# A change to a kernel

A Trainium2 kernel in raw Bass. Each change is traced through the code before it is run; then its result is given, and at the end why.

## The inputs

From the reference program:

~~~python
D_MODEL = 1024
BATCH = 1
SEQ = 512
DEPTH = 1
HEAD_DIM = 64
NSA_HEADS = 8
NSA_KV_GROUPS = 2
NSA_GROUP_SIZE = NSA_HEADS // NSA_KV_GROUPS
CMP_BLOCK = 32
CMP_STRIDE = 16
CMP_HIDDEN = 128
SEL_BLOCK = 64
SEL_TOP_N = 16
WINDOW = 512
Q_BLOCK = 128
FORCE_BONUS = 1.0e4
ROPE_THETA = 500000.0
ROPE_DIM = HEAD_DIM // 4
SGU_GROUPS = 4
SGU_CHUNK = 128
SGU_WIDTH = 512
SGU_GROUP_DIM = SGU_WIDTH // SGU_GROUPS
FFN_HIDDEN = -(-(8 * D_MODEL) // (3 * 256)) * 256
Q_WIDTH = NSA_HEADS * HEAD_DIM
KV_WIDTH = NSA_KV_GROUPS * HEAD_DIM
NSA_GATE_WIDTH = 3 * NSA_HEADS
MERGE_GATE_WIDTH = 2 * D_MODEL
IN_PROJ_WIDTH = Q_WIDTH + 6 * KV_WIDTH + NSA_GATE_WIDTH + 2 * SGU_WIDTH + MERGE_GATE_WIDTH
DEEPNORM_ALPHA = (2.0 * DEPTH) ** 0.25
DEEPNORM_BETA = (8.0 * DEPTH) ** -0.25
LN_EPS = 1e-5
NEG_INF = -1e30
kernel_name = "nsa_gmlp_hybrid_deepnorm"
~~~

The reference program's inputs, by name, type and shape:

~~~text
x: float32 [1, 512, 1024]
positions: int32 [1, 512]
w_in: float32 [1, 1024, 4376]
pe_ck: float32 [1, 32, 64]
w_ck1: float32 [1, 2048, 128]
w_ck2: float32 [1, 128, 64]
pe_cv: float32 [1, 32, 64]
w_cv1: float32 [1, 2048, 128]
w_cv2: float32 [1, 128, 64]
ln_sgu_g: float32 [1, 512]
ln_sgu_b: float32 [1, 512]
w_spatial: float32 [1, 4, 128, 128]
b_spatial: float32 [1, 4, 128]
w_branch_nsa: float32 [1, 512, 1024]
w_branch_sgu: float32 [1, 512, 1024]
w_out: float32 [1, 1024, 1024]
ln1_g: float32 [1, 1024]
ln1_b: float32 [1, 1024]
w_ffn_gate: float32 [1, 1024, 2816]
w_ffn_up: float32 [1, 1024, 2816]
w_ffn_down: float32 [1, 2816, 1024]
ln2_g: float32 [1, 1024]
ln2_b: float32 [1, 1024]
~~~

## The kernel

This version passes the check below. Parts that the changes do not touch are left out, as marked.

~~~python
def build_layer(nc, T):
    import math
    from contextlib import ExitStack
    import numpy as np
    import concourse.bass as bass
    from concourse import mybir
    fp32 = mybir.dt.float32
    f32r = mybir.dt.float32r
    i32 = mybir.dt.int32
    ALU = mybir.AluOpType
    ACT = mybir.ActivationFunctionType
    AX = mybir.AxisListType
    ds = bass.ds
    P = 128
    SEQ, D = T["x"].shape[1:]
    MT = SEQ // P
    KD = D // P
    DH = 64
    G, R = 2, 4
    PAIRS = R
    NCB = 31
    NB = 32
    STRIDE, BLOCK = 16, 32
    SG = 512
    F = T["w_ffn_gate"].shape[2]
    FT = F // P
# ... lines 27 to 37 left out
    U_Q, U_KVA, U_KVB, U_V, U_U = 0, 2, 4, 6, 8
    U_CK, U_MERGE0, U_CV, U_MERGE1 = 10, 11, 12, 13
    U_FILL0 = 14
    N_MERGE = 2 * D // 256
    U_BRANCH = U_FILL0 + N_MERGE - 2
# ... lines 43 to 48 stand in the diff
    FILL_BRANCH = (2.75, 1.75, 2.2)
    FILL_FIRST = 2
    x_d = T["x"][0].rearrange("(m p) c -> p m c", p=P)
    out_d = T["out"][0].rearrange("(m p) c -> p m c", p=P)
    w_in_d = T["w_in"][0].rearrange("(k p) n -> p k n", p=P)
# ... lines 54 to 69 left out
    with ExitStack() as ctx:
        def sb(name, shape, dt, scope=ctx):
            return scope.enter_context(nc.sbuf_tensor(name, shape, dt))
        def sem(name):
            return ctx.enter_context(nc.semaphore(name))
# ... lines 75 to 79 left out
        stage = (stage0, stage1)
        wh = sb("wh", [P, 2, 2048], f32r)
        wl = sb("wl", [P, 2, 2048], f32r)
        xh = sb("xh", [P, KD, SEQ], f32r)
        xl = sb("xl", [P, KD, SEQ], f32r)
        ath = sb("ath", [P, 4096], f32r)
        atl = sb("atl", [P, 4096], f32r)
        ident = sb("ident", [P, P], fp32)
        first = ExitStack()
# ... lines 89 to 119 left out
        pch = sb("pch", [P, P], f32r, first)
        pcl = sb("pcl", [P, P], f32r, first)
        pe_t = sb("pe_t", [P, 2, 16], fp32, first)
        w2 = sb("w2", [P, 3, DH], fp32, first)
        w2h = sb("w2h", [P, 3, DH], f32r, first)
        w2l = sb("w2l", [P, 3, DH], f32r, first)
        hidh = sb("hidh", [P, G * NB], f32r, first)
        hidl = sb("hidl", [P, G * NB], f32r, first)
        hvh = sb("hvh", [P, G, PAIRS, NB], f32r, first)
        hvl = sb("hvl", [P, G, PAIRS, NB], f32r, first)
        nmax = sb("nmax", [P, 2, G], fp32, first)
        rsum = sb("rsum", [P, 2, G], fp32, first)
        rinv = sb("rinv", [P, 2, G], fp32, first)
        vstat = sb("vstat", [P, MT, 6], fp32, first)
        vmv = sb("vmv", [P, MT, 2], fp32, first)
        vrs = sb("vrs", [P, 4, MT], fp32, first)
        first.close()
        second = ExitStack()
        hid_sg = sb("hid_sg", [P, 2, SEQ], fp32, second)
        y = sb("y", [P, MT, D], fp32, second)
        lng = sb("lng", [P, 2, D], fp32, second)
        lnb = sb("lnb", [P, 2, D], fp32, second)
# ... lines 142 to 147 stand in the diff
        second_l = sb("second_l", [P, 2048], f32r, early)
        first_h = sb("first_h", [P, 2048], f32r, early)
        first_l = sb("first_l", [P, 2048], f32r, early)
        early.close()
        fact = sb("fact", [P, FT, SEQ], fp32, second)
        second.close()
# ... lines 154 to 183 left out
        def rows_of(g):
            return slice(DH * g, DH * g + DH)
        def k_t(t, br, g):
            return att(t, 2048 + 512 * (G * br + g), 512)
        v_t = vs[:, :].rearrange("p (b m g c d) -> p b m g c d", b=2, m=MT, g=G, c=2)
        sgh = att(ath, 0, 2048).rearrange("p (k s) -> p k s", k=4)
        sgl = att(atl, 0, 2048).rearrange("p (k s) -> p k s", k=4)
# ... lines 191 to 196 stand in the diff
        PT0, O0, M0 = 2, 4, 6
        def ring(t, slot):
            return t[slot][:, :] if t is stage else t[:, slot, :]
        def w4(t, slot, n=512):
            return ring(t, slot)[:, 0:4 * n].rearrange("p (k n) -> p k n", k=4)
        def w8(t, slot):
            return ring(t, slot).rearrange("p (k n) -> p k n", k=8)
        def w2d(t, slot):
            return ring(t, slot).rearrange("p (f n) -> p f n", f=2)
        def w16(t, slot):
            return ring(t, slot).rearrange("p (j h) -> p j h", j=16)
        LATE = (96, -96)
        def arrived(u):
            if u < U_FILL0:
                return u % 2, 32 * (u // 2)
# ... lines 212 to 217 stand in the diff
        x_arrived = [sem(f"x_arrived{k}") for k in range(KD)]
        q_arrived = [sem(f"q_arrived{k}") for k in range(KD)]
        ident_ready = sem("ident_ready")
        small_arrived = sem("small_arrived")
        xt_done, xt_hi, xt_lo = sem("xt_done"), sem("xt_hi"), sem("xt_lo")
        rows_done = sem("rows_done")
        raw_act, raw_dve = sem("raw_act"), sem("raw_dve")
        pool_step, dve_step = sem("pool_step"), sem("dve_step")
# ... lines 226 to 250 left out
        st_done, st_hi, st_lo = sem("st_done"), sem("st_hi"), sem("st_lo")
        sig_ok = sem("sig_ok")
        br_done, br_prod = sem("br_done"), sem("br_prod")
        mg_ok, mg_hi, mg_lo = sem("mg_ok"), sem("mg_hi"), sem("mg_lo")
        x2_arrived, ln_arrived = sem("x2_arrived"), sem("ln_arrived")
        var_ok, sq_ok = sem("var_ok"), sem("sq_ok")
# ... lines 257 to 262 stand in the diff
        block = ctx.enter_context(nc.Block())
        STEPS = [(qt, g, pr, br) for qt in TILE_ORDER for g in range(G) for pr in range(2) for br in range(3)]
        N_STEPS = len(STEPS)
        SOFT_STEPS = [a for a in range(N_STEPS) if STEPS[a][3] < 2]
        SOFT = {a: s for s, a in enumerate(SOFT_STEPS)}
        PT_BANKS = [1 - pr if br == 2 else (qt + 2) // 2 for qt, g, pr, br in STEPS]
# ... lines 269 to 276 left out
        for v in range(N_FILL - 1):
            end = next(i for i in range(N_STEPS + 3) if fills_done(i + 1) >= 2 * v + 2)
            for quarter in range(4):
                at = end - end % 3 + 2 + 3 * (quarter // 2)
# ... lines 281 to 291 left out
        def _(sp):
            def load(u, slot, parts, lo=None):
                sp.wait_ge(w_lo, u - 1 if lo is None else lo)
                for dst, src in parts:
                    sp.dma_start(dst, src).then_inc(w_arrived[slot], 16)
# ... lines 297 to 303 left out
            for k in range(KD):
                sp.dma_start(x_sb[:, :, P * k:P * k + P], x_d[:, :, P * k:P * k + P]).then_inc(x_arrived[k], 16)
                sp.dma_start(w4(stage, k // 4)[:, k % 4, :], w_in_d[:, k, C_Q:C_Q + 512]).then_inc(q_arrived[k], 16)
# ... lines 307 to 365 left out
            for half in range(2):
                c = slice(512 * half, 512 * half + 512)
                sp.wait_ge(h_ok[half], MT + m + 1)
# ... lines 369 to 371 left out
        def _(pool):
# ... lines 373 to 407 left out
            def rotate(src, dst, heads):
# ... lines 409 to 412 left out
                pool.tensor_tensor(t[0], x1, cs, ALU.mult).then_inc(pool_step, 1)
                pool.tensor_tensor(t[1], x2, sn, ALU.mult).then_inc(pool_step, 1)
                pool.tensor_tensor(t[2], x2, cs, ALU.mult).then_inc(pool_step, 1)
                pool.tensor_tensor(t[3], x1, sn, ALU.mult).then_inc(pool_step, 1)
# ... lines 417 to 435 left out
            pool.tensor_tensor(k[..., HALF:2 * HALF], t[2], t[3], ALU.add).then_inc(roped, 1)
            pool.wait_ge(pe_ok, 1)
            for c, tok in ((0, tok_k), (1, tok_v)):
# ... lines 439 to 449 left out
                pool.tensor_tensor(flatl[:, c, :], src, flath[:, c, :].bitcast(fp32),
                                   ALU.subtract).then_inc(flat_ok, 1)
            pool.wait_ge(vln_ok, MT)
            pool.memset(vz[:, :, :, :, :].rearrange("p a b c d -> p (a b c d)").bitcast(fp32), 0.0).then_inc(vz_zero, 1)
            pool.wait_ge(w_lo, U_MERGE1 + 1)
            for br, v in ((0, kva[:, :, 3 * P:4 * P]), (1, kvb[:, :, P:2 * P])):
                for g in range(G):
                    src = v[:, :, DH * g:DH * g + DH]
                    hi = v_t[:, br, :, g, g, :]
                    step(pool.tensor_copy(hi, src))
                    pool.tensor_tensor(v_t[:, br, :, g, 1 - g, :], src, hi.bitcast(fp32),
                                       ALU.subtract).then_inc(vs_ok, 1)
            for i in range(N_STEPS + 3):
                if i - 1 in SOFT:
# ... lines 464 to 466 left out
                    pool.tensor_scalar(prob[:, a % 2, 1, 0:n], prob[:, a % 2, 1, 0:n], rinv[:, a % 2, 1:2], None,
                                       ALU.mult).then_inc(p_ok[1], 1)
                if i % 12 == 2 and 14 <= i < N_STEPS:
                    n = i // 12
                    qt = TILE_ORDER[n - 1]
# ... lines 472 to 477 stand in the diff
                came, count = arrived(u)
                act.wait_ge(w_arrived[came], count)
                act.wait_ge(w_used, u - 1)
                act.copy(wh[:, slot, 0:n], stage[came][:, 0:n]).then_inc(w_hi, 1)
            def late_split(u, slot):
                act.wait_ge(w_arrived[slot], 16 * (u - slot) + LATE[slot])
                act.wait_ge(w_used, u - 1)
                act.copy(wh[:, slot, :], stage[slot][:, :]).then_inc(w_hi, 1)
            def hi(dst, src):
                return act.copy(dst, src)
            for k in range(KD):
                act.wait_ge(xt_done, k + 1)
                hi(xh[:, k, :], ps[:, 4 + k % 4, :]).then_inc(xt_hi, 1)
                act.wait_ge(q_arrived[k], 16)
                hi(w4(wh, k // 4)[:, k % 4, :], w4(stage, k // 4)[:, k % 4, :]).then_inc(
                    quarter_hi if k % 4 < 3 else w_hi, 1)
            def take_rows(c, dst, n, m):
                act.wait_ge(rows_done, 3 * c + m + 1)
                act.copy(dst[:, m, :], ps[:, m, 0:n]).then_inc(raw_act, 1)
            def chunk(u, c, dst, n, n_next=2048, both=True):
                split(u + 2, 0, n_next)
# ... lines 499 to 508 left out
            act.copy(pe_t[:, :, :], ps[:, 7, 0:32].rearrange("p (c j) -> p c j", c=2)).then_inc(pe_ok, 1)
# ... lines 510 to 522 left out
            def operand_hi(t):
                act.wait_ge(tr_done, t + 1)
                bank = ps[:, 4 + t % 4, :]
                if t < 4:
                    for shifted in range(2):
                        for g in range(G):
                            of, to = rows_of(g), rows_of(g ^ shifted)
                            hi(k_t(ath, t - 2, g)[to, :], bank[of, :]).then_inc(op_hi, 1)
                else:
                    for h in range(2):
                        r = rows_of(h)
                        act.mul(q_t((t - 4) // 2)[r, 2 * (t % 2) + h, :], bank[r, :], -SCALE).then_inc(op_hi, 1)
# ... lines 535 to 541 left out
            hi(w2h[:, :, :], w2[:, :, :]).then_inc(w2_hi, 1)
# ... lines 543 to 549 left out
            def take_merge(f, u, second):
                if second:
                    act.wait_ge(w_used, u + 1)
# ... lines 553 to 558 left out
                act.copy(merge[:, f, :], ps[:, M0 + f % 2, :]).then_inc(merge_out, 1)
            def hidden(c, u):
                act.wait_ge(w_used, u + 1)
                act.activation(hid[:, c, :], ps[0:G * NB, 4 + c, 0:P], ACT.Silu).then_inc(hid_ok, 1)
            def hidden_hi(c):
                act.wait_ge(hid_tr, c + 1)
                src = ps[:, 2 + c, 256:256 + G * NB]
                if c == 0:
                    hi(hidh[:, :], src).then_inc(hid_hi, 1)
                else:
                    hi(hvh[:, :, :, :], each_head(src)).then_inc(hid_hi, 1)
# ... lines 570 to 574 left out
            hi(wth[:, :, :].rearrange("p g t -> p (g t)"), ps[:, 5, :]).then_inc(wt_hi, 1)
# ... lines 576 to 586 left out
            hi(oth[:, :, :], v_raw).then_inc(vh_ok, 1)
            act.wait_ge(sct_done, 1)
            act.copy(sct[:, 0, :], ps[:, 0, :]).then_inc(sct_out[0], 1)
# ... lines 590 to 593 left out
            for j in range(PAIRS):
                for g in range(G):
                    r = slice(NB * j, NB * j + NB)
                    hi(vz[r, g, j, g, :], ps[r, 3, DH * g:DH * g + DH]).then_inc(cmp_hi, 1)
# ... lines 598 to 614 left out
            for i in range(N_STEPS + 3):
                if 2 <= i < N_STEPS + 2:
# ... lines 617 to 620 left out
                    for b in range(PT_BANKS[a]):
                        act.wait_ge(pt_done, PT_BEFORE[a] + b + 1)
                        w = min(512, n - 512 * b)
                        if STEPS[a][3] == 2:
                            hi(pch[:, :], ps[:, PT0, 0:P]).then_inc(pt_hi, 1)
                        else:
                            hi(pth[:, 512 * b:512 * b + w], ps[:, PT0 + b, 0:w]).then_inc(pt_hi, 1)
# ... lines 628 to 641 left out
                for u, quarter in QUARTERS[i]:
                    if quarter == 0:
                        act.wait_ge(w_arrived[0], arrived(u)[1])
                        act.wait_ge(w_used, u - 1)
                    part = slice(512 * quarter, 512 * quarter + 512)
                    last = act.copy(wh[:, u % 2, part], stage[0][:, part])
                    last.then_inc(quarter_hi if quarter < 3 else w_hi, 1)
            for k in range(4):
                act.wait_ge(st_done, k + 1)
                hi(sgh[:, k, :], ps[:, 4 + k, :]).then_inc(st_hi, 1)
# ... lines 652 to 656 left out
            with act.Fori(0, 2) as c:
                late_split(2 * c + U_BRANCH + 2, 0)
                for f in range(4):
                    act.wait_ge(mg_ok, 4 * c + f + 1)
                    act.copy(xh[:, ds(4 * c + f, 1), :], merge[:, ds(4 * c + f, 1), :]).then_inc(mg_hi, 1)
                late_split(2 * c + U_BRANCH + 3, 1)
            def split_to(dst, u, slot, used):
                act.wait_ge(w_arrived[slot], arrived(u)[1])
                act.wait_ge(w_used, used)
                act.copy(dst, stage[slot][:, :]).then_inc(w_hi, 1)
            late_split(U_OUT + 2, 0)
            late_split(U_OUT + 3, 1)
            split_to(first_h[:, :], U_FFN, 0, U_BRANCH)
# ... lines 670 to 673 left out
            def ht_hi_of(m):
                act.wait_ge(ht_done, m + 1)
                hi(hth[:, :, P * m:P * m + P],
                   ps[:, 4 + 2 * (m % 2):6 + 2 * (m % 2), :].rearrange("p b (k t) -> p (b k) t", k=4)).then_inc(ht_hi, 1)
            root(0)
            split_to(second_h[:, :], U_FFN + 1, 1, U_BRANCH)
            root(1)
# ... lines 681 to 690 stand in the diff
                        act.wait_ge(ffn_half, 2 * i + 1)
# ... lines 692 to 707 stand in the diff
                    tiles_hi(2 * i + b + 2, b)
            late_split(U_DOWN + N_DOWN - 3, 0)
            tiles_hi(N_DOWN - 3, 0)
            split_to(late_h, U_DOWN + N_DOWN - 2, 1, U_DOWN)
            tiles_hi(N_DOWN - 2, 2)
            tiles_hi(N_DOWN - 1, 3)
            split_to(wh[:, 1, :], U_DOWN + N_DOWN - 1, 0, U_DOWN + N_DOWN - 3)
# ... lines 715 to 717 left out
        def _(dve):
            step = Steps(dve, dve_step)
            def split(u, slot, n=2048):
                dve.wait_ge(w_hi, u + 1)
                dve.tensor_tensor(wl[:, slot, 0:n], stage[slot][:, 0:n], wh[:, slot, 0:n].bitcast(fp32),
                                  ALU.subtract).then_inc(w_lo, 1)
            def fill_split(u):
                dve.wait_ge(w_hi, u + 1)
                dve.tensor_tensor(wl[:, u % 2, :], stage[0][:, :], wh[:, u % 2, :].bitcast(fp32),
                                  ALU.subtract).then_inc(w_lo, 1)
            def lo(dst, src, h):
                return dve.tensor_tensor(dst, src, h.bitcast(fp32), ALU.subtract)
            for k in range(KD):
                dve.wait_ge(xt_hi, k + 1)
                lo(xl[:, k, :], ps[:, 4 + k % 4, :], xh[:, k, :]).then_inc(xt_lo, 1)
                if k % 4 < 3:
                    dve.wait_ge(quarter_hi, 3 * (k // 4) + k % 4 + 1)
                else:
                    dve.wait_ge(w_hi, k // 4 + 1)
                lo(w4(wl, k // 4)[:, k % 4, :], w4(stage, k // 4)[:, k % 4, :], w4(wh, k // 4)[:, k % 4, :]).then_inc(
                    quarter_lo if k % 4 < 3 else w_lo, 1)
            def chunk(u, c, dst, n, n_next=2048, both=True):
# ... lines 740 to 742 left out
                dve.wait_ge(w_used, u + 2)
# ... lines 744 to 755 left out
            def operand_lo(t):
                bank = ps[:, 4 + t % 4, :]
                if t < 4:
                    dve.wait_ge(op_hi, 4 * (t - 1))
                    for shifted in range(2):
                        for g in range(G):
                            of, to = rows_of(g), rows_of(g ^ shifted)
                            lo(k_t(atl, t - 2, g)[to, :], bank[of, :], k_t(ath, t - 2, g)[of, :]).then_inc(op_lo, 1)
                else:
                    for h in range(2):
# ... lines 766 to 768 left out
                        dve.scalar_tensor_tensor(out=q[other, :], in0=bank[r, :], scalar=-SCALE,
                                                 in1=q[r, :].bitcast(fp32), op0=ALU.mult,
                                                 op1=ALU.subtract).then_inc(op_lo, 1)
# ... lines 772 to 778 left out
            lo(w2l[:, :, :], w2[:, :, :], w2h[:, :, :]).then_inc(w2_lo, 1)
# ... lines 780 to 782 left out
            dve.wait_ge(w_used, U_U + 2)
# ... lines 784 to 789 left out
            dve.tensor_scalar(vrs[:, 0, :], vmv[:, :, 1], EPS, None, ALU.add).then_inc(vsq_in, 1)
            def normalise_v():
# ... lines 792 to 797 left out
                for m in range(MT):
                    step(dve.scalar_tensor_tensor(out=v_raw[:, m, :], in0=v_raw[:, m, :], scalar=vmv[:, m, 0:1],
                                                  in1=ln_g[:, :], op0=ALU.subtract, op1=ALU.mult))
                    dve.scalar_tensor_tensor(out=v_raw[:, m, :], in0=v_raw[:, m, :], scalar=vrs[:, 3, m:m + 1],
                                             in1=ln_b[:, :], op0=ALU.mult, op1=ALU.add).then_inc(vln_ok, 1)
            def hidden_lo(c):
                dve.wait_ge(hid_hi, c + 1)
                src = ps[:, 2 + c, 256:256 + G * NB]
                if c == 0:
                    lo(hidl[:, :], src, hidh[:, :]).then_inc(hid_lo, 1)
                else:
                    lo(hvl[:, :, :, :], each_head(src), hvh[:, :, :, :]).then_inc(hid_lo, 1)
# ... lines 810 to 814 left out
            for g in range(G):
                dve.wait_ge(cmp_hi, G)
                dve.scalar_tensor_tensor(
                    out=kz_diag[1][g],
                    in0=ps[:, 2, NB * g:NB * g + NB].rearrange("p (k n) -> p k n", k=1).broadcast_to([P, PAIRS, NB]),
                    scalar=-1.0, in1=kz_diag[0][g].bitcast(fp32), op0=ALU.mult, op1=ALU.subtract).then_inc(cmp_lo, 1)
# ... lines 821 to 823 left out
            lo(otl[:, :, :], v_raw, oth[:, :, :]).then_inc(vl_ok, 1)
# ... lines 825 to 828 left out
            for j in range(PAIRS):
                for g in range(G):
                    r = slice(NB * j, NB * j + NB)
                    dve.wait_ge(cmp_hi, G + G * (j + 1))
                    lo(vz[r, g, j, 1 - g, :], ps[r, 3, DH * g:DH * g + DH], vz[r, g, j, g, :]).then_inc(cmp_lo, 1)
# ... lines 834 to 843 left out
            dve.tensor_tensor(rows, rows, per_row(cmax), ALU.subtract).then_inc(sc_max, 1)
            dve.wait_ge(gelu_ok, 2)
            for gs in range(4):
                dve.wait_ge(mix_done, gs + 1)
                uv = u_raw[:, :, P * gs:P * gs + P]
                dve.scalar_tensor_tensor(out=uv, in0=ps[:, 2 + gs, :].rearrange("p (n c) -> p n c", n=MT),
                                         scalar=bsp[:, gs:gs + 1], in1=uv, op0=ALU.add,
                                         op1=ALU.mult).then_inc(sgu_ok, 1)
            def weigh_cmp(part):
# ... lines 853 to 862 left out
                else:
                    dve.tensor_tensor(rows, rows, per_row(csum_f), ALU.mult).then_inc(pcmp_ok, 1)
            def norm_prob(i):
# ... lines 866 to 870 left out
                dve.tensor_tensor(rinv[:, a % 2, :], rinv[:, a % 2, :], gates[:, qt, g, 2 * pr:2 * pr + 2, 1 + br],
                                  ALU.mult).then_inc(rinv_ok, 1)
                dve.wait_ge(rinv_ok, a + 1)
                dve.tensor_scalar(prob[:, a % 2, 0, 0:n], prob[:, a % 2, 0, 0:n], rinv[:, a % 2, 0:1],
                                  None, ALU.mult).then_inc(p_ok[0], 1)
            def lo_prob(a):
                n = 2 * P * (STEPS[a][0] + 1)
                for b in range(PT_BANKS[a]):
                    dve.wait_ge(pt_hi, PT_BEFORE[a] + b + 1)
                    part = slice(512 * b, min(512 * b + 512, n))
                    if STEPS[a][3] == 2:
                        lo(pcl[:, :], ps[:, PT0, 0:P], pch[:, :]).then_inc(pt_lo, 1)
                    else:
                        lo(ptl[:, part], ps[:, PT0 + b, 0:part.stop - part.start], pth[:, part]).then_inc(pt_lo, 1)
            def first_fill(part):
                u, cols = U_FILL0 + 1, slice(*((0, 512), (512, 1024), (1024, 2048))[part])
                dve.wait_ge(w_hi, u + 1)
                last = lo(wl[:, u % 2, cols], stage[0][:, cols], wh[:, u % 2, cols])
                if part == 2:
                    last.then_inc(w_lo, 1)
            def lo_quarter(u, quarter):
                if quarter < 3:
                    dve.wait_ge(quarter_hi, 6 + 3 * (u - U_FILL0 - 2) + quarter + 1)
                else:
                    dve.wait_ge(w_hi, u + 1)
                part = slice(512 * quarter, 512 * quarter + 512)
                last = lo(wl[:, u % 2, part], stage[0][:, part], wh[:, u % 2, part])
                if quarter == 3:
                    last.then_inc(w_lo, 1)
            for i in range(N_STEPS + 3):
# ... lines 901 to 919 left out
                if i >= 5 and i % 3 == 2:
# ... lines 921 to 926 left out
                    if qt == TILE_ORDER[-1]:
                        dve.wait_ge(o_top, w + 1)
                        dve.tensor_tensor(otl[r, 2 * pr:2 * pr + 2, P * qt:P * qt + P], otop[r, 2 * pr:2 * pr + 2, :],
                                          obot[r, 2 * pr:2 * pr + 2, :], ALU.add).then_inc(o_end, 1)
# ... lines 931 to 934 left out
            for k in range(4):
                dve.wait_ge(st_hi, k + 1)
                lo(sgl[:, k, :], ps[:, 4 + k, :], sgh[:, k, :]).then_inc(st_lo, 1)
            split(U_BRANCH + 1, 1)
            with dve.Fori(0, 2) as c:
                dve.wait_ge(sig_ok, 2 * c + 2)
                for f in range(4):
                    if f < 3:
                        dve.wait_ge(br_done, 6 * c + f + 1)
                    else:
                        dve.wait_ge(w_used, 2 * c + U_BRANCH + 1)
                    gt = merge[:, ds(4 * c + f, 1), :]
                    dve.tensor_tensor(gt, gt, ps[:, f:f + 1, :], ALU.mult).then_inc(br_prod, 1)
                split(2 * c + U_BRANCH + 2, 0)
                for f in range(4):
                    if f < 3:
                        dve.wait_ge(br_done, 6 * c + 3 + f + 1)
                    else:
                        dve.wait_ge(w_used, 2 * c + U_BRANCH + 2)
                    gn, gt = merge[:, ds(4 * c + f, 1), :], merge[:, ds(4 * c + f + 8, 1), :]
                    dve.tensor_tensor(gt, gt, ps[:, 4 + f:5 + f, :], ALU.mult).then_inc(br_prod, 1)
                    dve.wait_ge(br_prod, 8 * c + 4 + f + 1)
                    dve.tensor_tensor(gn, gn, gt, ALU.add).then_inc(mg_ok, 1)
                    dve.wait_ge(mg_hi, 4 * c + f + 1)
                    dve.tensor_tensor(xl[:, ds(4 * c + f, 1), :], gn, xh[:, ds(4 * c + f, 1), :].bitcast(fp32),
                                      ALU.subtract).then_inc(mg_lo, 1)
                split(2 * c + U_BRANCH + 3, 1)
            def split_to(dst, src_h, u, slot):
                dve.wait_ge(w_hi, u + 1)
                lo(dst, stage[slot][:, :], src_h).then_inc(w_lo, 1)
# ... lines 965 to 970 left out
            def variance(m, groups=None):
                groups = stat[:, m, :, :] if groups is None else groups
                step(dve.bn_aggr(mv[:, m, :], groups.rearrange("p a b -> p (a b)")))
                dve.tensor_scalar(nrm[:, m, 0:1], mv[:, m, 1:2], EPS, None, ALU.add).then_inc(var_ok, 1)
            def norm(k):
# ... lines 976 to 996 left out
                for half in range(2):
                    c = slice(512 * half, 512 * half + 512)
                    dve.scalar_tensor_tensor(out=y[:, m, c], in0=y[:, m, c], scalar=t, in1=lnb[:, ln, c],
                                             op0=ALU.mult, op1=ALU.add).then_inc(h_ok[half], 1)
            def ht_lo_of(m):
                dve.wait_ge(ht_hi, m + 1)
                lo(htl[:, :, P * m:P * m + P],
                   ps[:, 4 + 2 * (m % 2):6 + 2 * (m % 2), :].rearrange("p b (k t) -> p (b k) t", k=4),
                   hth[:, :, P * m:P * m + P]).then_inc(ht_lo, 1)
            dve.wait_ge(x2_arrived, 16)
            split(U_OUT + 2, 0)
            for m in range(MT):
                if m < 3:
                    dve.wait_ge(rows_done, 15 + m + 1)
                else:
                    dve.wait_ge(w_used, U_OUT + 2)
# ... lines 1013 to 1015 left out
            split(U_OUT + 3, 1)
            split_to(first_l[:, :], first_h[:, :], U_FFN, 0)
            dve.wait_ge(ln_arrived, 64)
            for m in range(MT):
                if m < 3:
                    dve.wait_ge(rows_done, 18 + m + 1)
                else:
                    dve.wait_ge(w_used, U_FFN)
# ... lines 1024 to 1026 left out
                variance(m)
                if m == 2:
                    split_to(second_l[:, :], second_h[:, :], U_FFN + 1, 1)
                    ht_lo_of(1)
                norm(m)
                if m == 1:
# ... lines 1033 to 1059 stand in the diff
                    tiles_lo(2 * i + b + 2, b)
            split(U_DOWN + N_DOWN - 3, 0)
            tiles_lo(N_DOWN - 3, 0)
            split_to(late_l, late_h, U_DOWN + N_DOWN - 2, 1)
            tiles_lo(N_DOWN - 2, 2)
            tiles_lo(N_DOWN - 1, 3)
            split_to(wl[:, 1, :], wh[:, 1, :], U_DOWN + N_DOWN - 1, 0)
            for m in range(MT):
                for half in range(2):
                    dve.wait_ge(rows_out, 2 * m + half + 1)
                    step(add_rows(m, half, 2 * m + half))
                    step(moments(m, half))
# ... lines 1072 to 1074 left out
        def _(pe):
            def one_pass(i, out, sh, sl, mh, ml, start, stop):
                return pe.matmul(out, (sh, sh, sl)[i], (mh, ml, mh)[i], start=start and i == 0, stop=stop and i == 2)
            def mm3(*product):
                return [one_pass(i, *product) for i in range(3)][-1]
            def mm2(out, stationary, mh, ml, start, stop):
# ... lines 1081 to 1098 left out
            for k in range(KD):
# ... lines 1100 to 1104 left out
                else:
                    pe.wait_ge(w_lo, k // 4 + 1)
# ... lines 1107 to 1112 left out
                if k % 4 == 3:
                    last.then_inc(w_used, 1)
            def tokens(u, lh, ll, n, before, after=None):
                for kh in range(2):
                    pe.wait_ge(w_lo, u + kh + 1)
                    before(kh, None)
                    for m in range(MT):
# ... lines 1120 to 1127 left out
                        if m == MT - 1:
                            last.then_inc(w_used, 1)
# ... lines 1130 to 1164 left out
            def merge_piece(u, piece, f):
                half, k = piece // KD, piece % KD
                if piece == 0:
                    pe.wait_ge(w_lo, u + 1)
# ... lines 1169 to 1173 left out
                if k == KD - 1:
                    last.then_inc(w_used if half else merge_half, 1)
            def compress(c, u):
                pe.wait_ge(w_lo, u + 1)
                pe.wait_ge(flat_ok, c + 1)
                for j in range(16):
                    cols = slice(G * NB * j, G * NB * (j + 1))
                    last = mm3(ps[0:G * NB, 4 + c, 0:P], flath[:, c, cols], flatl[:, c, cols],
                               w16(wh, u % 2)[:, j, :], w16(wl, u % 2)[:, j, :], j == 0, j == 15)
                last.then_inc(w_used, 1)
# ... lines 1184 to 1196 left out
            for piece in range(2 * KD):
# ... lines 1198 to 1200 left out
                if piece == 9:
# ... lines 1202 to 1205 left out
                    mm3(ps[:, 2, 0:G * NB], k2h, k2l, hidh[:, :], hidl[:, :], True, True).then_inc(cmp_done, 1)
# ... lines 1207 to 1234 left out
            for gs in range(4):
                cols = slice(P * gs, P * gs + P)
# ... lines 1237 to 1308 left out
            with pe.Fori(0, 2) as c:
                for b, (oh, ol) in enumerate(((oth, otl), (sgh, sgl))):
                    pe.wait_ge(w_lo, 2 * c + U_BRANCH + b + 1)
# ... lines 1312 to 1321 left out
                    last.then_inc(w_used, 1)
# ... lines 1323 to 1327 left out
            def h_transposed(m):
                for h in h_ok:
                    pe.wait_ge(h, m + 1)
                if m >= 2:
                    pe.wait_ge(ht_lo, m - 1)
# ... lines 1333 to 1336 left out
            def last_rows(m, kh):
# ... lines 1338 to 1343 left out
                if m == MT - 1:
                    last.then_inc(w_used, 1)
                elif kh == 1:
                    last.then_inc(rows_done, 1)
            pe.wait_ge(w_lo, U_OUT + 3)
            last_rows(0, 0)
            last_rows(1, 0)
            pe.wait_ge(w_lo, U_OUT + 4)
# ... lines 1352 to 1359 left out
            def ffn_tile(b, f, gh, gl, tok=slice(0, SEQ)):
                for k in range(KD):
                    col = slice(P * f, P * f + P)
                    last = mm3(ps[:, 2 * b + f, tok], gh[:, k, col], gl[:, k, col], hth[:, k, tok], htl[:, k, tok],
                               k == 0, k == KD - 1)
                return last
            views = [tuple(t[:, :].rearrange("p (k n) -> p k n", k=8) for t in pair)
                     for pair in ((first_h, first_l), (second_h, second_l))]
            h_transposed_at = {(0, 1): 2, (1, 1): 3}
            pe.wait_ge(ht_lo, 2)
            for half in range(2):
                tok = slice(SEQ // 2 * half, SEQ // 2 * half + SEQ // 2)
                for b, (gh, gl) in enumerate(views):
                    if half == 0:
                        pe.wait_ge(w_lo, U_FFN + b + 1)
                        pe.wait_ge(mg_lo, KD + MT + 2 * b + 2)
                    elif b == 0:
                        pe.wait_ge(ht_lo, MT)
                    for f in range(2):
                        if half == 0 and (b, f) in h_transposed_at:
                            h_transposed(h_transposed_at[b, f])
                        last = ffn_tile(b, f, gh, gl, tok)
# ... lines 1382 to 1393 stand in the diff
                return mm3(ps[:, 2 * m + half, :], ah[:, ring, f, tok], al[:, ring, f, tok], dh[:, f, c], dl[:, f, c],
                           start, stop)
            def down_unit(j, slot, start=False):
                pe.wait_ge(w_lo, U_DOWN + 1 + j)
                pe.wait_ge(a_lo, j + 1)
                for m in ((2, 3, 0, 1) if start else range(MT)):
                    if start and m == 0:
                        pe.wait_ge(fact_ok, FT)
                    for f in range(2):
                        for half in range(2):
                            last = down(m, half, f, slot, w2d(wh, slot), w2d(wl, slot), start and f == 0, False)
                last.then_inc(w_used, 1)
            down_unit(0, 0, True)
            down_unit(1, 1)
            with pe.Fori(1, (N_DOWN - 3) // 2) as i:
                for b in range(2):
                    down_unit(2 * i + b, b)
            late = ((0, w2d(wh, 0), w2d(wl, 0)),
                    (2, late_h.rearrange("p (f n) -> p f n", f=2), late_l.rearrange("p (f n) -> p f n", f=2)),
                    (3, w2d(wh, 1), w2d(wl, 1)))
            for m in range(MT):
                order = ([(half, j) for half in range(2) for j in range(3)] if m else
                         [(half, j) for j in range(3) for half in range(2)])
                for half, j in order:
                    ring, dh, dl = late[j]
                    if m == 0 and half == 0:
                        pe.wait_ge(w_lo, U_DOWN + N_DOWN - 2 + j)
# ... lines 1421 to 1443 left out
~~~

## The check

Each version is built for the chip and then run in the instruction-level simulator with its race detector on. The run must end, and the outputs must be finite and agree with the reference within bounds. A version can fail by a data race, a semaphore race, a deadlock, NaN or inf, wrong values, a read of memory that it has not written, or a refusal by the build. The simulator fills memory that was never written with NaN and refuses most reads of bytes that still belong to an earlier tile.

## Change 1, to the kernel above

~~~diff
--- before.py
+++ after.py
@@ -43,6 +43,8 @@
     U_OUT = U_BRANCH + 4
     U_FFN = U_OUT + 4
     U_DOWN = U_FFN + FT
+    U_SEVEN = U_FFN + 4
+    N_SEVEN = FT - 4
     N_DOWN = FT // 2
     TILE_ORDER = (0, 1, 3, 2)
     FILL_SHARE = {0: 1.0, 1: 1.1, 2: 1.0, 3: 1.1, -1: 0.95}
@@ -142,6 +144,8 @@
         stat = sb("stat", [P, MT, 2, 6], fp32, second)
         mv = sb("mv", [P, MT, 2], fp32, second)
         nrm = sb("nrm", [P, MT, 5], fp32, second)
+        mix = sb("mix", [P, 4, 512], fp32, second)
+        part_sum = sb("part_sum", [P, 2, 256], fp32, second)
         early = ExitStack()
         sb("fact_before", [P, FT - 16, SEQ], fp32, early)
         second_h = sb("second_h", [P, 2048], f32r, early)
@@ -191,6 +195,18 @@
         hth = ath[:, :].rearrange("p (k s) -> p k s", k=KD)
         htl = atl[:, :].rearrange("p (k s) -> p k s", k=KD)
         late_h, late_l = ath[:, 0:2048], atl[:, 0:2048]
+        def raw_quads(b, ks, f):
+            return stage[b][:, :].rearrange("p (k n) -> p k n", k=8)[:, ks, P * f:P * f + P]
+        K0, K1, K01 = slice(0, 4), slice(4, 8), slice(0, 8)
+        def quads(t, q, count=1):
+            flat_t = t[:, :, :].rearrange("p a b -> p (a b)")
+            return flat_t[:, 512 * q:512 * (q + count)].rearrange("p (k c) -> p k c", c=P)
+        def h_quad(t, ks, half):
+            return t[:, ks, 256 * half:256 * half + 256]
+        def t_quad(t, q):
+            return t[:, 2 * q:2 * q + 2, :].rearrange("p a b -> p (a b)").rearrange("p (k c) -> p k c", c=256)
+        def t_raw_quad(q):
+            return t_quad(fact, 1 + q // 2) if q % 2 else t_quad(mix, q // 2)
         ah = xh[:, :, :].rearrange("p (r f) s -> p r f s", f=2)
         al = xl[:, :, :].rearrange("p (r f) s -> p r f s", f=2)
         ps = ctx.enter_context(nc.psum_tensor("ps", [P, 8, 512], fp32))
@@ -212,6 +228,8 @@
             if u <= U_BRANCH:
                 return 0, 32 * (U_FILL0 // 2 - 1) + 32 * (u - U_FILL0 + 1)
             return u % 2, 32 * (u // 2) + LATE[u % 2]
+        def late_count(u, slot):
+            return 16 * (u - slot) + LATE[slot]
         w_arrived = [sem("w_arrived0"), sem("w_arrived1")]
         w_hi, w_lo, w_used = sem("w_hi"), sem("w_lo"), sem("w_used")
         quarter_hi, quarter_lo = sem("quarter_hi"), sem("quarter_lo")
@@ -257,6 +275,10 @@
         h_ok = [sem("h_ok0"), sem("h_ok1")]
         ht_done, ht_hi, ht_lo = sem("ht_done"), sem("ht_hi"), sem("ht_lo")
         ffn_half, silu_ok, fact_ok = sem("ffn_half"), sem("silu_ok"), sem("fact_ok")
+        t_raw, t_hi, t_lo = sem("t_raw"), sem("t_hi"), sem("t_lo")
+        mix_s1, mix_s2, mix_s3, mix_s4 = [sem(f"mix_s{k}") for k in range(1, 5)]
+        quad_hi, quad_lo = sem("quad_hi"), sem("quad_lo")
+        prod_done, prod_copy, prod_read, sum_ok = sem("prod_done"), sem("prod_copy"), sem("prod_read"), sem("sum_ok")
         a_hi, a_lo = sem("a_hi"), sem("a_lo")
         rows_out = sem("rows_out")
         stored = sem("stored")
@@ -472,6 +494,25 @@
                     pool.wait_ge(o_top, PAIRS * n)
                     pool.tensor_tensor(otl[:, :, P * qt:P * qt + P], otop[:, :, :], obot[:, :, :],
                                        ALU.add).then_inc(o_lo, 1)
+            def mix_first(n, b, again=True):
+                pool.wait_ge(w_arrived[b], late_count(n + U_SEVEN, b))
+                if again:
+                    pool.wait_ge(quad_lo, 3 * n - 1)
+                pool.tensor_tensor(quads(mix, 0), raw_quads(b, K0, 1), raw_quads(b, K1, 1),
+                                   ALU.add).then_inc(mix_s1, 1)
+            def mix_third(n, b):
+                pool.wait_ge(mix_s4, n + 1)
+                pool.tensor_tensor(quads(mix, 3), raw_quads(b, K0, 0), raw_quads(b, K0, 1),
+                                   ALU.subtract).then_inc(mix_s3, 1)
+            pool.wait_ge(t_lo, 2)
+            mix_first(0, 0, False)
+            mix_third(0, 0)
+            mix_first(1, 1)
+            mix_third(1, 1)
+            with pool.Fori(1, N_SEVEN // 2) as j:
+                for b in range(2):
+                    mix_first(2 * j + b, b)
+                    mix_third(2 * j + b, b)
         @block.scalar
         def _(act):
             def split(u, slot, n=2048):
@@ -681,10 +722,15 @@
             ht_hi_of(0)
             ht_hi_of(1)
             root(2)
+            split_to(wh[:, 0, :], U_FFN + 2, 0, U_OUT + 3)
             ht_hi_of(2)
             root(3)
             ht_hi_of(3)
-            def ffn(i):
+            split_to(wh[:, 1, :], U_FFN + 3, 1, U_FFN)
+            def t_hi_of(k, q):
+                act.wait_ge(t_raw, k + 1)
+                hi(t_quad(xh, q), t_raw_quad(q)).then_inc(t_hi, 1)
+            def silu_rows(i):
                 u = 2 * i + U_FFN
                 for f in range(2):
                     if f == 0:
@@ -692,16 +738,75 @@
                     else:
                         act.wait_ge(w_used, u + 1)
                     act.activation(hid_sg[:, f, :], ps[:, f, :], ACT.Silu).then_inc(silu_ok, 1)
-                late_split(u + 2, 0)
-                late_split(u + 3, 1)
-                act.wait_ge(fact_ok, 2 * i + 2)
+            t_hi_of(0, 0)
+            t_hi_of(1, 2)
+            silu_rows(0)
+            t_hi_of(2, 1)
+            t_hi_of(3, 3)
+            act.wait_ge(fact_ok, 2)
+            silu_rows(1)
+            def mix_hi(n, pair):
+                act.wait_ge((mix_s2, mix_s4)[pair], n + 1)
+                if pair:
+                    act.wait_ge(mix_s3, n + 1)
+                hi(quads(wh, 2 + 2 * pair, 2), quads(mix, 2 * pair, 2)).then_inc(quad_hi, 1)
+            def raw_hi(n, b):
+                act.wait_ge(w_arrived[b], late_count(n + U_SEVEN, b))
+                hi(quads(wh, 0, 2), raw_quads(b, K01, 0)).then_inc(quad_hi, 1)
+            def last_hi(n, b):
+                act.wait_ge(w_used, n + U_SEVEN)
+                hi(quads(wh, 6), raw_quads(b, K1, 1)).then_inc(w_hi, 1)
+            def prod_out(n):
+                act.wait_ge(prod_done, 5 * n + 1)
+                act.copy(part_sum[:, 0, :], ps[:, 0, 0:256]).then_inc(prod_copy, 1)
+            def silu_sums(n, f):
+                act.wait_ge(sum_ok, 2 * n + f + 1)
+                act.activation(hid_sg[:, f, :], hid_sg[:, f, :], ACT.Silu).then_inc(silu_ok, 1)
+            def seven(n, b, begin=False, end=False):
+                if not begin:
+                    act.wait_ge(prod_read, 4 * n - 2)
+                prod_out(n)
+                if not end:
+                    act.wait_ge(prod_done, 5 * n + 2)
+                    raw_hi(n + 1, 1 - b)
+                if not end:
+                    act.wait_ge(prod_done, 5 * n + 3)
+                    mix_hi(n + 1, 0)
+                if b == 0:
+                    silu_sums(n, 0)
+                if not end:
+                    act.wait_ge(prod_done, 5 * n + 5)
+                    mix_hi(n + 1, 1)
+                    last_hi(n + 1, 1 - b)
+                if b == 0:
+                    silu_sums(n, 1)
+            act.wait_ge(w_used, U_SEVEN - 1)
+            raw_hi(0, 0)
+            mix_hi(0, 0)
+            act.wait_ge(w_used, U_SEVEN)
+            mix_hi(0, 1)
+            last_hi(0, 0)
+            seven(0, 0, begin=True)
+            seven(1, 1)
+            with act.Fori(1, N_SEVEN // 2 - 1) as j:
+                for b in range(2):
+                    seven(2 * j + b, b)
+            seven(N_SEVEN - 2, 0)
             def tiles_hi(j, slot):
                 act.copy(ah[:, slot, :, :], fact[:, ds(2 * j, 2), :]).then_inc(a_hi, 1)
-            with act.Fori(0, FT // 2 - 1) as i:
-                ffn(i)
+            n = N_SEVEN - 1
+            act.wait_ge(w_arrived[0], late_count(U_DOWN, 0))
+            act.wait_ge(prod_read, 4 * n - 2)
+            prod_out(n)
+            act.wait_ge(prod_done, 5 * n + 2)
+            hi(wh[:, 0, 0:1024], stage[0][:, 0:1024]).then_inc(quad_hi, 1)
+            act.wait_ge(prod_done, 5 * n + 3)
+            hi(wh[:, 0, 1024:2048], stage[0][:, 1024:2048]).then_inc(w_hi, 1)
+            act.wait_ge(fact_ok, FT - 2)
             tiles_hi(0, 0)
+            late_split(U_DOWN + 1, 1)
             tiles_hi(1, 1)
-            ffn(FT // 2 - 1)
+            act.wait_ge(fact_ok, FT)
             with act.Fori(0, (N_DOWN - 5) // 2) as i:
                 for b in range(2):
                     late_split(2 * i + U_DOWN + b + 2, b)
@@ -1033,27 +1138,144 @@
                     ht_lo_of(0)
             ht_lo_of(2)
             ht_lo_of(3)
-            def ffn(i):
-                u = 2 * i + U_FFN
-                split(u + 2, 0)
+            split(U_FFN + 2, 0)
+            def whole(q, ks, half):
+                step(dve.tensor_tensor(t_raw_quad(q), h_quad(hth, ks, half).bitcast(fp32),
+                                       h_quad(htl, ks, half).bitcast(fp32), ALU.add))
+            def differ(out, x, z):
+                dve.tensor_tensor(t_raw_quad(out), t_raw_quad(x), t_raw_quad(z), ALU.subtract).then_inc(t_raw, 1)
+            dve.wait_ge(ht_lo, MT)
+            whole(2, K0, 1)
+            whole(0, K0, 0)
+            differ(0, 2, 0)
+            whole(1, K1, 1)
+            differ(2, 1, 2)
+            dve.wait_ge(t_raw, 2)
+            differ(1, 1, 0)
+            whole(3, K1, 0)
+            dve.wait_ge(t_raw, 3)
+            differ(3, 3, 1)
+            def rows_of_fact(i):
                 for f in range(2):
                     dve.wait_ge(silu_ok, 2 * i + f + 1)
                     if f == 0:
                         dve.wait_ge(ffn_half, 2 * i + 2)
                     else:
-                        dve.wait_ge(w_used, u + 2)
+                        dve.wait_ge(w_used, 2 * i + U_FFN + 2)
                     dve.tensor_tensor(fact[:, ds(2 * i + f, 1), :], hid_sg[:, f:f + 1, :], ps[:, 2 + f:3 + f, :],
                                       ALU.mult).then_inc(fact_ok, 1)
-                split(u + 3, 1)
+            rows_of_fact(0)
+            split(U_FFN + 3, 1)
+            for k, q in enumerate((0, 2, 1, 3)):
+                dve.wait_ge(t_hi, k + 1)
+                lo(t_quad(xl, q), t_raw_quad(q), t_quad(xh, q)).then_inc(t_lo, 1)
+            def mix_second(n, b):
+                dve.wait_ge(mix_s1, n + 1)
+                dve.tensor_tensor(quads(mix, 1), quads(mix, 0), raw_quads(b, K0, 0), ALU.subtract).then_inc(mix_s2, 1)
+            def mix_fourth(n, b):
+                dve.wait_ge(mix_s2, n + 1)
+                dve.tensor_tensor(quads(mix, 2), raw_quads(b, K1, 0), quads(mix, 1), ALU.subtract).then_inc(mix_s4, 1)
+            def raw_lo(n, b):
+                dve.wait_ge(quad_hi, 3 * n + 1)
+                lo(quads(wl, 0, 2), raw_quads(b, K01, 0), quads(wh, 0, 2)).then_inc(quad_lo, 1)
+            def mix_lo(n, pair):
+                dve.wait_ge(quad_hi, 3 * n + 2 + pair)
+                lo(quads(wl, 2 + 2 * pair, 2), quads(mix, 2 * pair, 2), quads(wh, 2 + 2 * pair, 2)).then_inc(quad_lo, 1)
+            def last_lo(n, b):
+                dve.wait_ge(w_hi, n + U_SEVEN + 1)
+                lo(quads(wl, 6), raw_quads(b, K1, 1), quads(wh, 6)).then_inc(w_lo, 1)
+            def tile_half(n, b, f, half):
+                cols = slice(256 * half, 256 * half + 256)
+                return hid_sg[:, f:f + 1, cols] if b == 0 else fact[:, ds(n + 3 + f, 1), cols]
+            def prod(bank):
+                return ps[:, bank:bank + 1, 0:256]
+            first, shared = part_sum[:, 0:1, :], part_sum[:, 1:2, :]
+            def sum_11(n, b):
+                if b == 0:
+                    dve.wait_ge(fact_ok, n + 4)
+                dve.wait_ge(prod_copy, n + 1)
+                dve.wait_ge(prod_done, 5 * n + 2)
+                dve.tensor_tensor(tile_half(n, b, 0, 0), first, prod(1), ALU.add).then_inc(prod_read, 1)
+            def sums_shared(n, b, begin=False):
+                dve.wait_ge(prod_done, 5 * n + 3)
+                if not begin:
+                    dve.wait_ge(prod_read, 4 * n)
+                dve.tensor_tensor(shared, first, prod(5), ALU.add).then_inc(prod_read, 1)
+                dve.wait_ge(prod_read, 4 * n + 2)
+                dve.tensor_tensor(tile_half(n, b, 1, 1), shared, prod(4), ALU.add).then_inc(prod_read, 1)
+            def sum_12(n, b):
+                dve.wait_ge(prod_done, 5 * n + 4)
+                dve.wait_ge(prod_read, 4 * n + 3)
+                dve.tensor_tensor(tile_half(n, b, 0, 1), tile_half(n, b, 1, 1), prod(6), ALU.add).then_inc(sum_ok, 1)
+            def sum_22(n, b):
+                dve.wait_ge(prod_done, 5 * n + 5)
+                dve.wait_ge(sum_ok, 2 * n + 1)
+                half = tile_half(n, b, 1, 1)
+                dve.tensor_tensor(half, half, prod(7), ALU.add)
+                dve.tensor_tensor(tile_half(n, b, 1, 0), shared, prod(7), ALU.add).then_inc(prod_read, 1)
+            def sum_21(n, b):
+                dve.wait_ge(w_used, n + U_SEVEN + 1)
+                dve.wait_ge(prod_read, 4 * n + 4)
+                half = tile_half(n, b, 1, 0)
+                dve.tensor_tensor(half, half, prod(2), ALU.add).then_inc(sum_ok, 1)
+            def fact_of(n, f):
+                dve.wait_ge(silu_ok, n + f + 4)
+                dve.wait_ge(sum_ok, 2 * n + f + 1)
+                gt = fact[:, ds(n + 3 + f, 1), :]
+                dve.tensor_tensor(gt, hid_sg[:, f:f + 1, :], gt, ALU.mult).then_inc(fact_ok, 1)
+            def seven(n, b, begin=False):
+                sum_11(n, b)
+                mix_second(n + 1, 1 - b)
+                raw_lo(n + 1, 1 - b)
+                mix_fourth(n + 1, 1 - b)
+                sums_shared(n, b, begin)
+                mix_lo(n + 1, 0)
+                sum_12(n, b)
+                if b:
+                    fact_of(n, 0)
+                sum_22(n, b)
+                mix_lo(n + 1, 1)
+                sum_21(n, b)
+                last_lo(n + 1, 1 - b)
+                if b:
+                    fact_of(n, 1)
+            mix_second(0, 0)
+            mix_fourth(0, 0)
+            raw_lo(0, 0)
+            mix_lo(0, 0)
+            rows_of_fact(1)
+            mix_lo(0, 1)
+            last_lo(0, 0)
+            seven(0, 0, True)
+            seven(1, 1)
+            with dve.Fori(1, N_SEVEN // 2 - 1) as j:
+                for b in range(2):
+                    seven(2 * j + b, b)
+            seven(N_SEVEN - 2, 0)
             def tiles_lo(j, slot):
                 dve.wait_ge(a_hi, j + 1)
                 dve.tensor_tensor(al[:, slot, :, :], fact[:, ds(2 * j, 2), :], ah[:, slot, :, :].bitcast(fp32),
                                   ALU.subtract).then_inc(a_lo, 1)
-            with dve.Fori(0, FT // 2 - 1) as i:
-                ffn(i)
+            def first_down(part):
+                if part:
+                    dve.wait_ge(w_hi, U_DOWN + 1)
+                else:
+                    dve.wait_ge(quad_hi, 3 * N_SEVEN + 1)
+                cols = slice(1024 * part, 1024 * part + 1024)
+                return lo(wl[:, 0, cols], stage[0][:, cols], wh[:, 0, cols])
+            n = N_SEVEN - 1
+            sum_11(n, 1)
+            first_down(0)
+            sums_shared(n, 1)
+            first_down(1).then_inc(w_lo, 1)
             tiles_lo(0, 0)
+            sum_12(n, 1)
+            fact_of(n, 0)
+            sum_22(n, 1)
+            sum_21(n, 1)
+            fact_of(n, 1)
+            split(U_DOWN + 1, 1)
             tiles_lo(1, 1)
-            ffn(FT // 2 - 1)
             with dve.Fori(0, (N_DOWN - 5) // 2) as i:
                 for b in range(2):
                     split(2 * i + U_DOWN + b + 2, b)
@@ -1382,12 +1604,45 @@
                         if half == 1:
                             last.then_inc(w_used if f else ffn_half, 1)
             pe.wait_ge(silu_ok, 2)
-            with pe.Fori(1, FT // 2) as i:
-                for b in range(2):
-                    pe.wait_ge(w_lo, 2 * i + U_FFN + b + 1)
-                    for f in range(2):
-                        ffn_tile(b, f, w8(wh, b), w8(wl, b)).then_inc(w_used if f else ffn_half, 1)
-                pe.wait_ge(silu_ok, 2 * i + 2)
+            for b in range(2):
+                pe.wait_ge(w_lo, U_FFN + 2 + b + 1)
+                for f in range(2):
+                    ffn_tile(b, f, w8(wh, b), w8(wl, b)).then_inc(w_used if f else ffn_half, 1)
+            def product(q, bank, mh, ml):
+                for k in range(4):
+                    last = mm3(ps[:, bank, 0:256], quads(wh, q)[:, k, :], quads(wl, q)[:, k, :], mh[:, k, :], ml[:, k, :],
+                               k == 0, k == 3)
+                return last
+            def seven(n, begin=False):
+                pe.wait_ge(quad_lo, 3 * n + 1)
+                if not begin:
+                    pe.wait_ge(prod_copy, n)
+                product(0, 0, h_quad(hth, K0, 0), h_quad(htl, K0, 0)).then_inc(prod_done, 1)
+                if not begin:
+                    pe.wait_ge(prod_read, 4 * n - 3)
+                product(1, 1, h_quad(hth, K1, 0), h_quad(htl, K1, 0)).then_inc(prod_done, 1)
+                pe.wait_ge(quad_lo, 3 * n + 2)
+                if not begin:
+                    pe.wait_ge(prod_read, 4 * n - 1)
+                product(2, 4, t_quad(xh, 0), t_quad(xl, 0))
+                product(3, 5, t_quad(xh, 1), t_quad(xl, 1)).then_inc(prod_done, 1)
+                pe.wait_ge(quad_lo, 3 * n + 3)
+                if not begin:
+                    pe.wait_ge(prod_read, 4 * n)
+                product(4, 6, h_quad(hth, K1, 1), h_quad(htl, K1, 1)).then_inc(prod_done, 1)
+                product(5, 7, t_quad(xh, 2), t_quad(xl, 2)).then_inc(prod_done, 1)
+                pe.wait_ge(w_lo, n + U_SEVEN + 1)
+                if begin:
+                    pe.wait_ge(fact_ok, 4)
+                else:
+                    pe.wait_ge(sum_ok, 2 * n)
+                product(6, 2, t_quad(xh, 3), t_quad(xl, 3)).then_inc(w_used, 1)
+            pe.wait_ge(silu_ok, 4)
+            pe.wait_ge(t_lo, 4)
+            seven(0, True)
+            with pe.Fori(1, N_SEVEN) as n:
+                seven(n)
+            pe.wait_ge(prod_read, 4 * N_SEVEN)
             def down(m, half, f, ring, dh, dl, start, stop):
                 tok = slice(P * m, P * m + P)
                 c = slice(512 * half, 512 * half + 512)
~~~

### Trace

1. Hunks in order.
- Constants: FT = 22, so N_SEVEN = 18. With U_BRANCH = 20, U_OUT = 24 and U_FFN = 28, U_SEVEN = 32 and U_DOWN = 54.
- Memory: `mix` (8192 B) and `part_sum` (2048 B) join `second`, and `fact` with its aliases moves up 10 KiB.
- View helpers, `late_count`, and 14 semaphores.
- Pool: `mix_first`, `mix_third`.
- ACT and DVE: T operands kept in xh/xl, quads of wh/wl, partial sums, and a new tail.
- PE: units 30 and 31 as before, then 18 trips of seven products in banks 0, 1, 4, 5, 6, 7, 2.

2. Space. Seven 16384 B buffers (stage pair, wh, wl, xh, xl, ath, atl) plus ident give 115200. `second` is 37168 + 10240 + 45056 = 92464. With `second` the total is 207664 of about 212,800 B, so about 5,100 are spare in that phase. Lines 75–79 are left out and may hold tensors; nothing printed overflows.

3. Aliasing. `fact_before` is tiles 0–5, second_h 6–9, second_l 10–13, first_h 14–17, first_l 18–21. The T scratch in `fact` is `t_quad(fact, 1)` and `t_quad(fact, 2)`, tiles 2–5, clear of the weights still being read. Could the moved first_h hit live data of `first`? ACT writes it after `late_split(U_OUT + 3, 1)`, which waits for w_used of U_OUT + 2, past the merge work.

4. Is the algebra right? Let A11 = W[K0,f0], A12 = W[K1,f0], A21 = W[K0,f1], A22 = W[K1,f1], with B indexed by K half and token half. `mix` quads are S1 = A21+A22, S2 = S1−A11, S4 = A12−S2, S3 = A11−A21. The `whole`/`differ` calls give q0 = B12−B11, q2 = B22−B12, q1 = B22−q0, q3 = B21−q1. Products are A11·B11 (bank 0), A12·B21 (1), S1·q0 (4), S2·q1 (5), S4·B22 (6), S3·q2 (7), A22·q3 (2). Sums: C11 = b0+b1; shared = b0+b5; shared+b4+b6 = C12; shared+b4+b7 = C22; shared+b7+b2 = C21. This is the Winograd form with T4 negated and added, so every sign agrees.

5. T construction. Each `whole` is stepped, `differ(1,1,0)` waits t_raw 2, and `differ(3,3,1)` waits t_raw 3. The order q0, q2, q1, q3 matches ACT's `t_hi_of` and DVE's enumerate. xh was the output projection's operand; ACT has already waited w_used ≥ U_FFN in `split_to(wh[:, 1, :], ...)`. DVE passed the same count at m = 3.

6. Does Pool overwrite T in `mix`? `pool.wait_ge(t_lo, 2)` covers q0 and q2, the two held there. q1 and q3 sit in `fact`; `rows_of_fact(1)` writes tiles 2–3 after the DVE `lo` of q1, which waited for ACT's read.

7. Mix reuse. n = 1: `mix_first` waits quad_lo 2, which is raw_lo(0) then mix_lo(0,0), so quad 0 is free. Middle n = 7 waits 20 = 3·6+2. Last n = 17 waits 50 = 3·16+2. Quads 1 and 2 are rewritten by DVE behind its waits on mix_s1 and mix_s2, which cover its own earlier reads, with ACT's reads inside the quad_hi waits. Quad 3 is written after mix_s4 of n, which DVE issues after mix_lo(n−1,1); the Trainium skill calls the VectorE queue strict FIFO.

8. Can SP overwrite stage while Pool reads it? The load of u waits w_lo u−1. `last_lo(n)` needs w_hi, and `last_hi` follows `mix_hi(n,1)`, which waits mix_s3 n+1. Pool's last read is therefore included. w_lo gets one increment per unit: 30, 31, eighteen `last_lo`, then `first_down(1)` for 54.

9. wh/wl reuse. raw_hi(n+1) follows prod_done 5n+2 (quads 0–1); mix_hi(n+1,0) follows 5n+3 (2–3); mix_hi(n+1,1) follows 5n+5 (4–5); last_hi waits w_used n+1+U_SEVEN (6). Initially slot 0 is released by w_used 31 and slot 1 by 32. The PE increments prod_done on products 0, 1, 3, 4, 5, five per trip.

10. PSUM. Before trip n the PE waits prod_copy n (bank 0), prod_read 4n−3 (bank 1), 4n−1 (4, 5), 4n (6, 7), sum_ok 2n (2). prod_read order is sum_11, shared, half(1,1), sum_22: four per trip, so each covers its readers. On trip 0, silu_ok 4 frees banks 0–1, ht_lo 4 frees 4–7, fact_ok 4 frees 2–3. No DVE sum has two PSUM inputs.

11. Bank 2/3 during units 29 and 31: does the PE overwrite before `rows_of_fact(0)` reads? It waits w_lo U_FFN+4, given by `split(U_FFN + 3, 1)`, issued after `rows_of_fact(0)`.

12. The unsignalled first add of `sum_22`: its result is read after sum_ok from the later `sum_21` on the same FIFO. `sum_12`'s earlier read of that half is closed by the sum_ok 2n+1 wait.

13. Counts. silu_ok: 4 plus 2 per even n, so n = 1 needs 5 and 6 and has 6; n = 17 needs 21, 22 and has 22. fact_ok: n = 2 needs 6 = 4+2; n = 16 needs 20. part_sum row 0 waits prod_read 4n−2, past both its readers.

14. Deadlock, trip 0. DVE's raw_lo(0) needs raw_hi(0), which follows `silu_rows(1)`, needing of DVE's row steps fact_ok 2 only, already given. Trip 1: `fact_of(1,0)` needs silu_ok 5, already issued. The early `split_to` of U_FFN+2 needs w_used U_OUT+3; the PE lines 1352–1359 are unseen, but DVE's m = 3 row already needs the later w_used U_FFN.

15. Tail, n = 17. ACT writes wh slot 0 after prod_done 87 and 88, then `tiles_hi(0,0)` over xh quad 0, whose product ended at 88. DVE's `tiles_lo(0,0)` follows sums_shared's wait on 88. Slot 1's quad 1 also ended there. `late_split(U_DOWN + 1, 1)` waits w_used 54, product 6. quad_hi 55 is the 1024-column hi. The PE's banks 4–7 for `down` wait prod_read 72, banks 0–3 fact_ok 22.

16. Loop bounds: Pool covers n 0–17; DVE and ACT loops cover 2–15 with 16 outside, preparing 17; PE covers 1–17. All semaphores new here have one incrementing engine each.

17. Weighing. No fault followed. The riskiest access is Pool reading stage beside SP's reload, closed by `act.wait_ge(mix_s3, n + 1)` ahead of w_lo. Remaining doubt is the unseen space, unseen PE order, and numerical slack of the seven-product form with three passes. The forecast is a pass.

Verdict before the run: it passes the check (chance of passing: 83 in 100).

### Result

The version passed the check. It also gave the right result on a Trainium2 chip.

## Why change 1 passed

A near version failed with a data race:

~~~text
RaceCondition: Single-core race (core 0)
READ(atl) without proper synchronization with prior op WRITE(atl) which is DVE instruction #546, but this READ is only synchronized with DVE instructions through #545.
Prior Instruction I-2603 : DVE TensorTensor wait:S[ht_hi]>=3 out=[dt.float32r@atl_set+256:[[4096, 128], [512, 8], [1, 128]]] in=[dt.float32@ps_set+2048:[[4096, 128], [1, 1024]], dt.float32@ath_set+256:[[4096, 128], [512, 8], [1, 128]]] op=AluOpType.subtract  update:S[ht_lo]++1
[cut]
~~~

From that version to this one (the hunks that bear on the fault; 12 others are left out):

~~~diff
--- before.py
+++ after.py
@@ -1151,4 +1145,5 @@
             def differ(out, x, z):
                 dve.tensor_tensor(t_raw_quad(out), t_raw_quad(x), t_raw_quad(z), ALU.subtract).then_inc(t_raw, 1)
+            dve.wait_ge(ht_lo, MT)
             whole(2, K0, 1)
             whole(0, K0, 0)
~~~

The first risk is VectorE's own first read of `htl`, a view of `atl`. `whole(2, K0, 1)` takes columns 256–511 of `hth` and `htl`, and the same engine has just written those columns of `htl` in `ht_lo_of(2)` and `ht_lo_of(3)`. Before those reads stands `dve.wait_ge(ht_lo, MT)`. `ht_lo` rises by one per token tile, so 4 means that all four writes have completed.

The near version lacks that line. Its message names a READ of `atl` ordered only through DVE instruction #545, and the WRITE #546 (I-2603) with `wait:S[ht_hi]>=3` at offset 256 of `atl`, 128 columns in each of 8 rows: `ht_lo_of(2)`. The reader's instruction is not named; likely it is that first `whole`.

The rule comes from the message and from the Trainium skill's page on VectorE: queue order does not by itself make a same-engine read-after-write safe, and a semaphore is one of the things that the page says remove the hazard. With the wait the version passed, in the simulator and on the chip. What the near version does on a chip is not run.

The hazards on the reused mixes, quads and banks are closed by waits, among them those on `quad_hi`, `quad_lo`, `mix_s4`, `prod_done`, `prod_copy`, `prod_read`, `sum_ok` and `w_used`; `mix_s3` keeps Pool's reads of the stage ahead of its reload.

The trace in hindsight. Steps 6 to 13 carry the forecast through waits that recount correctly. Step 5 checks the waits inside the T construction but never asks what orders VectorE's first read of `htl`; `dve.wait_ge(ht_lo, MT)` goes unquoted there.

False: step 1, "U_DOWN = 54": `U_FFN + FT` is 28 + 22 = 50. Step 1, "14 semaphores": the diff adds 13. Step 8, "`first_down(1)` for 54": unit 50. Step 15, "waits w_used 54": `late_split(U_DOWN + 1, 1)` waits for 50, which product 6 of n = 17 supplies, so the closure stands.

Steps 2 and 14 leaned on left-out lines. The pass settles space, PE order and numerical slack for this check.

To carry over. When a change makes VectorE read a buffer that VectorE itself has just written, look before the first read for a wait that covers the write, such as one on the writer's semaphore at the full count, or an explicit drain; queue order alone does not cover it.
